# A change to a kernel

A Trainium2 kernel in raw Bass. Each change is traced through the code before it is run; then its result is given, and at the end why.

## The inputs

From the reference program:

~~~python
D_MODEL = 1024
BATCH = 1
SEQ = 256
DEPTH = 2
N_MIXERS = 2
HEAD_DIM = 64
N_HEADS = D_MODEL // HEAD_DIM
N_KV = 4
GQA = N_HEADS // N_KV
ROT_DIM = HEAD_DIM // 4
ROPE_THETA = 500000.0
NORM_EPS = 1e-6
Q_W = N_HEADS * HEAD_DIM
KV_W = N_KV * HEAD_DIM
CMP_LEN = 32
CMP_STRIDE = 16
CMP_HID = 4 * HEAD_DIM
SEL_BLOCK = 64
SEL_COUNT = 8
WINDOW = 256
NSA_Q_BLOCK = 32
NSA_IN = 2 * Q_W + 6 * KV_W + 3 * N_HEADS
MOBA_BLOCK = 256
MOBA_TOPK = 3
MOBA_Q_BLOCK = 8
MOBA_IN = 2 * Q_W + 2 * KV_W
N_A = (DEPTH + 1) // 2
N_B = DEPTH // 2
DEPTH_2 = 1
FFN_HIDDEN = 2816
FFN_RESIDUAL_WEIGHT = 0.5
MLA_HEADS = 8
MLA_NOPE_DIM = 64
MLA_ROPE_DIM = 32
MLA_V_DIM = 64
Q_LORA_RANK = 192
KV_LORA_RANK = 128
ROPE_THETA_2 = 10000.0
MAX_POS_OFFSET = 1024
FOX_HEADS = 8
FOX_HEAD_DIM = 64
FOX_WIDTH = FOX_HEADS * FOX_HEAD_DIM
FOX_BF_MIN = 1.0
FOX_BF_MAX = 6.0
MLA_WIDTH = MLA_HEADS * MLA_V_DIM
Q_BLOCK = 128
RMS_EPS = 1e-6
IN_WIDTH = sum(IN_SPLIT_SIZES)
_drawn_inputs = setup_inputs
def setup_inputs(seed=0):
    out = dict(first_inputs(seed))
    for name, value in second_inputs(seed + 1).items():
        if name != "x":
            out[name + "_2"] = value
    return out
def setup_inputs(seed=0):
    import zlib
    import numpy as np
    out = dict(_drawn_inputs(seed))
    spreads = {}
    factors = {'norm_g': 8.0,
     'ada_b': 5.153,
     'nsa_q_norm': 8.0,
     'nsa_k_norm': 8.0,
     'nsa_cmp_pe': 7.2,
     'nsa_cmp_b1': 8.0,
     'nsa_gate_b': 8.0,
     'moba_q_norm': 8.0,
     'moba_k_norm': 8.0,
     'ffn1_norm_2': 6.582,
     'mix_norm_2': 8.0,
     'mla_q_lat_norm_2': 8.0,
     'mla_kv_lat_norm_2': 22.754,
     'mla_q_nope_gain_2': 22.884,
     'mla_q_rope_gain_2': 27.446,
     'mla_k_nope_gain_2': 21.895,
     'mla_k_rope_gain_2': 32.736,
     'fox_q_gain_2': 8.0,
     'fox_k_gain_2': 8.0,
     'b_gate_2': 64.0,
     'ffn2_norm_2': 25.868}
    for name, (base, spread) in spreads.items():
        noise = np.random.default_rng([zlib.crc32(name.encode()), seed]).standard_normal(out[name].shape)
        drawn = base * np.exp(spread * noise) if base else spread * noise
        out[name] = __import__('jax').numpy.asarray(drawn.astype(out[name].dtype))
    for name, factor in factors.items():
        out[name] = (out[name] * factor).astype(out[name].dtype)
    return out
~~~

## The kernel

This version passes the check below. Parts that the changes do not touch are left out, as marked.

~~~python
import numpy as np
import concourse.bass as bass
from concourse import mybir
from concourse.alu_op_type import AluOpType as ALU
from contextlib import ExitStack
F32, F32R, I32 = mybir.dt.float32, mybir.dt.float32r, mybir.dt.int32
ACT = mybir.ActivationFunctionType
AX = mybir.AxisListType
P = 128
D = 1024
S = 256
TT = S // P
KT = D // P
HD = 64
NH, NKV = 16, 4
# ... lines 16 to 21 left out
CJ = CMP_LEN // 2
# ... lines 23 to 30 left out
Z_FIRST = 5
NRAW, NSPLIT = 7, 4
HALVES = (slice(0, 64), slice(64, 128))
# ... lines 34 to 52 left out
    heads = one("nsa_q0") + one("cmp_w1_0", CJ, 256, False) + one("nsa_q1")
    heads += one("nsa_gate", KT, P) + one("cmp_w1_1", CJ, 256, False)
    nsa = (in_turn(one("nsa_z0") + one("nsa_z1"), a[:8]) + a[8:14] + out[0:1] + a[14:18] + out[1:2] + a[18:22]
           + out[2:3] + a[22:] + out[4:6] + out[3:4] + out[6:])
    moba = in_turn(b[:3], z[Z_FIRST:]) + b[3:] + out2[0:3] + out2[4:5] + out2[3:4] + out2[5:]
# ... lines 58 to 68 left out
    units, at = [], 0
# ... lines 70 to 74 left out
    at, out = 0, {}
# ... lines 76 to 109 left out
class Signal:
# ... lines 111 to 117 left out
    def at(self, key=0):
        return self.sem, self.values[key] if self.counted else 0
    def now(self):
        return self.sem, self.n
# ... lines 122 to 124 left out
    def wait_ge(self, sem, value):
        if self.met.get(sem.name, 0) < value:
            self.eng.wait_ge(sem, value)
            self.met[sem.name] = value
class Rehearsal:
    def then_inc(self, sem, by):
        return self
    def wait_ge(self, sem, value):
        return self
# ... lines 134 to 138 left out
def program(nc, wts, cols_d, rows_d, const_d, pos_d, gate_bias_d, x_d, out_d):
    units, _ = unit_list()
    of, size = {}, {}
# ... lines 142 to 147 left out
    with ctx:
        def sb(name, shape, dt=F32, on=ctx):
            return on.enter_context(nc.sbuf_tensor(name, shape, dt))
        signals = []
        def signal(name, by=1):
            signals.append(Signal(ctx.enter_context(nc.semaphore(name)), by))
            return signals[-1]
        raw = [sb(f"w_raw{i}", [P, UNIT]) for i in range(NRAW)]
        w_hi = [sb(f"w_hi{i}", [P, UNIT], F32R) for i in range(NSPLIT)]
# ... lines 157 to 162 stand in the diff
        pos = sb("pos", [P, NANG], I32)
        cond = sb("cond", [P, KT])
        stats = sb("stats", [P, 1012])
# ... lines 166 to 172 left out
        cs1, sn1 = (sb(n, [P, TT + 1, 2, 8]) for n in ("cs1", "sn1"))
        cs2, sn2 = (sb(n, [P, TT, 2, 16]) for n in ("cs2", "sn2"))
        turn_of = {name: (n, *(sb(f"{name}_{k}", [P, TT, 2, n // 2]) for k in ("cos", "sin")))
# ... lines 176 to 182 stand in the diff
        table = lambda z, t: z[:, t, :, :].rearrange("p a f -> p (a f)")
        bcast = lambda a, shape: a.to_broadcast(shape)
        ident, ones = con("ident"), con("ones")
# ... lines 186 to 195 left out
        mix = ExitStack()
        tokq = sb("tokq", [P, TT, 1024], on=mix)
        qs = sb("qs", [P, NH, S], F32R, on=mix)
        kh, kl = (sb(n, [P, NKV, 2, S], F32R, on=mix) for n in ("kh", "kl"))
        tokv = sb("tokv", [P, TT, 8, HD + 2], on=mix)
        zs = sb("zs", [P, 16, S], on=mix)
        soft_t = [sb(f"soft_t{i}", [P, 6 * P], on=mix) for i in range(2)]
        mx = sb("mx", [P, TT, NH, 2], F32R, on=mix)
# ... lines 204 to 206 left out
        kc2 = sb("kc2", [P, 2, HD], on=mix)
        kc_hl = sb("kc_hl", [P, 2, P], F32R, on=mix)
        factors = sb("factors", [P, TT, 3, NH], on=mix)
        parts_of_o = sb("parts_of_o", [P, TT, 2, 3, HD], on=mix)
        vc = sb("vc", [P, NKV, HD], on=mix)
        gated = sb("gated", [P, 2, S], on=mix)
        gate_lin = gated[:, 0, :]
# ... lines 214 to 220 stand in the diff
        mix.close()
        ffn1 = ExitStack()
        ffn_a = {1: [sb(f"a1_{n}", [P, FT, S], F32R, on=ffn1) for n in ("hi", "lo")]}
# ... lines 224 to 243 left out
        ffn_a[2] = [sb(f"a2_{n}", [P, FT, S], F32R, on=ffn2) for n in ("hi", "lo")]
# ... lines 245 to 256 left out
        rounded, rested, streamed = (signal(n) for n in ("w_rounded", "w_rested", "w_streamed"))
        dve_step, act_step, pool_step = (signal(n) for n in ("dve_step", "act_step", "pool_step"))
        masks_done = signal("masks_done")
        filled, zeroed, cond_done, turns_reduced, cos_reduced, sin_done, cos_done, tables_done = (
# ... lines 261 to 263 left out
        ada_scaled, ada_summed, ada_mac, ada_turned, ada_cols, ada_done, gate_row_done = (
# ... lines 265 to 270 left out
        hn_copied, hn_squared, hn_summed, hn_power, hn_scaled, hn_roped, heads_turned, heads_placed, mix_placed = (
            signal(n) for n in ("hn_copied", "hn_squared", "hn_summed", "hn_power", "hn_scaled", "hn_roped",
                                "heads_turned", "heads_placed", "mix_placed"))
        parity_even, parity_odd, tokens_paired, flat_done, cmp_used, gelu_done, cmp_down, kc_squared, kc_normed = (
            signal(n) for n in ("parity_even", "parity_odd", "tokens_paired", "flat_done", "cmp_used", "gelu_done",
                                "cmp_down", "kc_squared", "kc_normed"))
        kc_power, kc_doubled, kc_turned, kc_placed, vc_done, c_scored, c_masked, c_shifted, c_exped = (
            signal(n) for n in ("kc_power", "kc_doubled", "kc_turned", "kc_placed", "vc_done", "c_scored", "c_masked",
                                "c_shifted", "c_exped"))
        c_turned, pc_done, kc_rounded = signal("c_turned"), signal("pc_done"), signal("kc_rounded")
# ... lines 281 to 288 stand in the diff
            signal(n) for n in ("o_gated", "o_rounded", "o_rested", "o_evicted", "o_summed", "o_turned",
                                "heads_rounded"))
        y_gated, x_added, silu_done, act_done, a_rounded, a_rested = (
            signal(n) for n in ("y_gated", "x_added", "silu_done", "act_done", "a_rounded", "a_rested"))
        ffn_gated, ffn_upped, rs_spread, ffn_rowed = (
            signal(n) for n in ("ffn_gated", "ffn_upped", "rs_spread", "ffn_rowed"))
# ... lines 295 to 302 left out
        heads = lambda z, tt, w: z[:, tt, 0:8 * w].rearrange("p (h d) -> p h d", d=w)
# ... lines 304 to 329 left out
        fillings, slots = {"nsa": [], "moba": []}, {"nsa": [], "moba": []}
        for s, per, branches, order in (("nsa", 2, slice(0, 2), (6, 2, 3, 4)), ("moba", 4, slice(0, 1), (6, 7, 4, 5))):
            nb = branches.stop
            for n in range(3 * NH // per):
# ... lines 334 to 336 left out
                fillings[s].append(dict(
                    t=t, bank=bank, all=banks[bank][:, :].rearrange("p (g n) -> p g n", n=wd), last=h0 + nh - 1,
                    mx=mx[:, t, h0:h0 + nh, :].rearrange("p h b -> p (h b)") if nb > 1 else mx[:, t, h0:h0 + nh, 0],
                    items=[(banks[bank][:, j * nb * wd:(j + 1) * nb * wd].rearrange("p (b n) -> p b n", b=nb),
# ... lines 341 to 350 left out
        def last_filling(s, h):
            return (s, 3 * (h // (2 if s == "nsa" else 4)) + 2)
        def values_of(s):
            n = 3 if s == "nsa" else 2
            return [banks[b][:, 0:2 * n * (HD + 2)].rearrange("p (a b d) -> p a b d", a=2, b=n) for b in (7, 1)]
        def turned_items(e_):
# ... lines 357 to 362 stand in the diff
            return [dict(q=lambda t, h=h: q2_t[0:w, h, t * P:(t + 1) * P], k=lambda n, h=h: k2_t[0:w, h, 0:n],
                         v=lambda j, h=h: tokv2[:, j, v0 + h // 2 * P:v0 + (h // 2 + 1) * P], scale=scale,
                         out=o_acc[:, (h % 2) * S:(h % 2 + 1) * S],
                         close=kt0 + h // 2 if h % 2 else None, st=[stat(TT) for _ in range(4)])
# ... lines 367 to 378 left out
        def tensor(e):
            w = Lane(e)
            def linear(name, pair, lhs, ready, tokens_out, free, k0=0, late=lambda k: [], between=None):
                hi, lo = lhs
                kts, n = size[name]
                pb, k = pairs[pair], 0
                for j, u in enumerate(of[name]):
# ... lines 386 to 394 left out
                    for t in range(TT if tokens_out else 0):
# ... lines 396 to 402 left out
                        mm.then_inc(*streamed((u, t)))
# ... lines 404 to 414 left out
                    if not tokens_out:
                        mm.then_inc(*streamed((u, 1)))
# ... lines 417 to 475 left out
            def k_turns(name, br, bank, free):
# ... lines 477 to 479 left out
                turn(bank, [((g2 * TT + tt) * P, tokk[:, tt, br * S + g2 * P:br * S + (g2 + 1) * P])
                            for g2 in range(2) for tt in range(TT)]).then_inc(*heads_turned((name, br)))
# ... lines 482 to 519 left out
            def maxima_scores(s, n, free):
# ... lines 521 to 523 left out
                w.wait_ge(*heads_placed.at((f"{s}_q{f['last'] // 8}", f["last"] % 8 // 4)))
                w.wait_ge(*heads_placed.at(("nsa_kskw", 1) if s == "nsa" else ("moba_kv", 0)))
# ... lines 526 to 528 left out
                for j, (o, q, k) in enumerate(f["items"]):
                    mm = e.matmul(o, q, k, start=f["t"] == 1 and j == 0, stop=f["t"] == 0 and j == len(f["items"]) - 1,
                                  skip_group_check=True)
                if f["t"] == 1:
                    mm = e.matmul(f["all"][:, :, P:S], unit_r[:, :], mask, start=False, stop=True,
                                  skip_group_check=True)
                mm.then_inc(*m_scored((s, n)))
            def filling_free(s, n, first):
                for m in range(n - 1, -1, -1):
                    if fillings[s][m]["bank"] == fillings[s][n]["bank"] and n not in first:
                        return m_reduced.at((s, m))
                return first[n]
            def turned_scores(s, i, x, free):
# ... lines 542 to 557 stand in the diff
                def values(i, x):
                    it, p = slots[s][i]["items"][x], soft_t[x]
                    w.wait_ge(*exped.at((s, i, x, 1)))
                    for at in v_ready[:2 if s == "nsa" and x == 0 else None]:
                        w.wait_ge(*at)
                    v = [tokv[:, j, it["v"], 0:HD + 1] for j in range(TT)]
# ... lines 564 to 594 left out
            def attention(s, items, pt, qk_ready, v_ready, bank_free, o_free, hook):
                n = len(items)
                for i in range(n + 5):
                    hook(i, 0)
                    if i < n:
# ... lines 600 to 604 left out
                        e.matmul(bank[:, P:3 * P], it["q"](1), it["k"](S), start=True,
                                 stop=True).then_inc(*scored((s, i)))
# ... lines 607 to 753 left out
                    tile_products(f"nsa_out{half}", j, t, 1 + half, (o_hi, o_lo), lambda k, _: o_two("nsa")(k))
# ... lines 755 to 759 left out
            tile_turns(0, [ada_cols.at(9), o_evicted.at(("nsa", 7))])
# ... lines 761 to 764 left out
                        tile_turns(1, [y_gated.at(("nsa", 1, 0)), y_gated.at(("nsa", 1, 1))])
# ... lines 766 to 915 left out
        def scalar(e):
# ... lines 917 to 929 left out
            def copy(out, src, **more):
                return e.activation(out, src, ACT.Copy, **more)
# ... lines 932 to 962 left out
            def norm_rounds(i, kps=range(KT // 2), scale=None):
                for kp in kps:
                    k = 2 * kp
                    for kk in range(2):
                        w.wait_ge(*cols_in.at())
                        w.wait_ge(*x_turned.at((i, kp)))
                        copy(h_hi[:, k + kk, :], turned_x(i, kp)[:, kk * S:(kk + 1) * S],
                             scale=scale[:, k + kk:k + kk + 1]).then_inc(*h_rounded((i, k + kk)))
            def head_squares(name, *after):
# ... lines 972 to 975 left out
                for tt in range(TT):
                    w.wait_ge(*streamed.at((of[name][-1], tt)))
# ... lines 978 to 982 left out
            def head_copies(name, *after):
# ... lines 984 to 988 left out
                for tt in range(TT):
                    w.wait_ge(*streamed.at((of[name][-1], tt)))
                    copy(dst(tt), by_head(h["pair"][tt][:, 0:c], d)).then_inc(*hn_copied((name, tt)))
            def copied_squares(name, *after):
# ... lines 993 to 997 left out
                for tt in range(TT):
                    w.wait_ge(*(keys_copied if name == "mla_kn" else hn_copied).at((name, tt)))
                    e.activation(by_head(squares[:, tt, 0:c], d), dst(tt), ACT.Square,
                                 scale=d ** -0.5).then_inc(*hn_squared((name, tt)))
            def q_places(name, gain, p2, bank):
                h = int(name[-1]) * 8 + 4 * p2
                w.wait_ge(*cols_in.at())
                w.wait_ge(*heads_turned.at((name, p2)))
                for i, here in enumerate(HALVES):
                    copy(qs[here, h:h + 4, :].rearrange("p (k i) s -> p i k s", i=2)[:, i, :, :],
                         bank[here, :].rearrange("p (k s) -> p k s", k=2),
                         scale=col(gain)[here, :]).then_inc(*heads_rounded((name, p2, i)))
            def k_places(name, gain, br, bank):
                w.wait_ge(*heads_turned.at((name, br)))
                for i, here in enumerate(HALVES):
                    for there in HALVES:
                        copy(kh[there, :, br, :].rearrange("p (k i) s -> p i k s", i=2)[:, i, :, :],
                             bank[here, :].rearrange("p (k s) -> p k s", k=2),
                             scale=col(gain)[here, :]).then_inc(*heads_rounded((name, br, i)))
            def scale_chunk(c, j):
# ... lines 1018 to 1020 left out
                for kk in range(units[u][2]):
# ... lines 1022 to 1025 left out
                    copy(ada_acc[c % 2][:, :] if k == 0 else src, src,
                         scale=cond[:, k:k + 1]).then_inc(*ada_scaled((c, k)))
            def z_half(name, pair, i):
                v = tmp[i]
                w.wait_ge(*streamed.at((of[name][-1], i if name.startswith("moba") else 1)))
                if i == 0:
                    w.wait_ge(*dve_free_tmp(name))
                e.activation(v[:, :], pairs[pair][i][:, :], ACT.Tanh, scale=0.5).then_inc(*z_tanh((name, i)))
# ... lines 1034 to 1046 stand in the diff
                    for x in range(2 if i < n else 0):
                        if i:
                            w.wait_ge(*valued.at((s, i - 1, x)))
                        w.wait_ge(*scored.at((s, i, x, 0)))
                        e.activation(soft_t[x][:, 0:2 * S], banks[4 + x][:, :], ACT.Exp,
                                     scale=HD ** -0.5).then_inc(*exped((s, i, x, 0)))
                        w.wait_ge(*scored.at((s, i, x, 1)))
                        e.activation(soft_t[x][:, 2 * S:3 * S], banks[6][:, x * S:(x + 1) * S], ACT.Exp,
                                     scale=HD ** -0.5).then_inc(*exped((s, i, x, 1)))
                    hook(i, 0)
                    pr = slots[s][i - 2]["close"] if 0 <= i - 2 < n else None
                    if pr is not None:
                        w.wait_ge(*(o_gated if s == "nsa" else o_turned).at((s, pr)))
                        src = gated[:, :, :] if s == "nsa" else banks[0][:, :].rearrange("p (k s) -> p k s", k=2)
                        copy(o_hi[:, 2 * pr:2 * pr + 2, :], src).then_inc(*o_rounded((s, pr)))
                    hook(i, 1)
            def attention(s, items, sm, pt, hook):
                n = len(items)
                for i in range(n + 6):
                    hook(i, 0)
                    if 0 <= i - 6 < n and items[i - 6]["close"] is not None:
                        pr = items[i - 6]["close"]
                        w.wait_ge(*valued.at((s, i - 6)))
                        for here, o in zip(HALVES, o_half):
                            copy(o2_hi[here, pr, :], o).then_inc(*o_rounded((s, pr)))
                    if 0 <= i - 4 < n:
# ... lines 1073 to 1076 left out
                        copy(pt[j % 2][:, :], banks[6][:, 0:3 * P]).then_inc(*p_copied((s, j)))
                    hook(i, 1)
                    if 0 <= i - 1 < n:
                        j = i - 1
                        m, it = sm[j % 4], items[j]
# ... lines 1082 to 1106 left out
            rounds(of["nsa_kskw"][1], 0)
            rounds(of["nsa_kcvc"][2], 0)
            rounds(of["nsa_kcvc"][3], 0)
            norm_spreads((2, 3))
            rounds(of["nsa_kcvc"][2])
            rounds(of["nsa_kcvc"][3])
# ... lines 1113 to 1119 stand in the diff
                w.wait_ge(*parity_even.at(tt))
                copy(by_parity[:, tt, :, 1, :], by_head(pairs[0][tt][:, :], HD),
                     scale=con("parity")[:, 1:2]).then_inc(*parity_odd(tt))
            for u in of["nsa_kskw"]:
                rounds(u)
            head_squares("nsa_kskw", squared.at((0, 1, 1)))
# ... lines 1126 to 1135 left out
            def gelu(i):
                w.wait_ge(*cmp_used.at(of[f"cmp_w1_{i}"][-1]))
                w.wait_ge(*zeroed.at(0))
# ... lines 1139 to 1153 left out
            for j, u in enumerate(of["cmp_w1_1"]):
# ... lines 1155 to 1158 left out
                if j == 2:
                    w.wait_ge(*kc_turned.at())
                    copy(kc_hl[:, 0, :], banks[5][:, 0:P]).then_inc(*kc_rounded())
            gelu(1)
            w.wait_ge(*gate_biased.at())
            e.activation(gate_lin[:, :], gate_lin[:, :], ACT.Tanh, scale=0.5).then_inc(*gate_tanh())
            for j, u in enumerate(of["nsa_vsvw"]):
                rounds(u)
                if j == 1:
                    w.wait_ge(*cmp_down.at(1))
                    w.wait_ge(*zeroed.at(2))
                    for g in range(NKV):
                        gs = slice(g * CPAD, (g + 1) * CPAD)
                        copy(vc[gs, g, :], banks[6][gs, 0:HD]).then_inc(*vc_done(g))
# ... lines 1173 to 1177 left out
            for tt in range(TT):
                w.wait_ge(*streamed.at((of["nsa_vsvw"][-1], tt)))
                copy(tokv[:, tt, :, 0:HD], by_head(pairs[1][tt][:, :], HD)).then_inc(*v_done(("nsa", tt)))
# ... lines 1181 to 1185 left out
            def compressed_weights(tt):
                w.wait_ge(*c_shifted.at(tt))
                dst = scr[:, tt, 512:1024].rearrange("p (r g a n) -> p g r a n", r=4, g=2, a=2)
                for gp in range(2):
                    e.activation(dst[:, gp, :, :, :],
                                 scr[:, tt, gp * S:(gp + 1) * S].rearrange("p (r a n) -> p r a n", r=4, a=2),
                                 ACT.Exp, scale=HD ** -0.5).then_inc(*c_exped((tt, gp)))
            def compressed_copy(tt, bank):
                w.wait_ge(*c_turned.at(tt))
                copy(pc_t[:, :, tt * P:(tt + 1) * P],
                     bank[:, :].rearrange("p (r t) -> p r t", r=4)).then_inc(*pc_done(tt))
            for j, u in enumerate(of["nsa_z1"]):
                rounds(u, 4)
                if j == 0:
# ... lines 1200 to 1207 stand in the diff
                    compressed_weights(1)
                    compressed_copy(0, banks[1])
            def nsa_hook(i, step):
                if step == 0 and i == 0:
                    compressed_copy(1, banks[0])
                    z_half("nsa_z1", 1, 0)
# ... lines 1214 to 1222 left out
            def tile_scales(t):
                w.wait_ge(*norm_power.at((1, t)))
                w.wait_ge(*c_turned.at(1))
                for j in range(2):
                    half = slice(j * 512, (j + 1) * 512)
                    copy(scr[:, t, half], x[:, t, half], scale=norm_rs[1][:, t:t + 1]).then_inc(*x_scaled((1, j, t)))
            def tile_round(t, kp):
                k, here = 2 * kp, slice(t * P, (t + 1) * P)
# ... lines 1231 to 1262 left out
            for tt in range(TT):
                w.wait_ge(*streamed.at((of["moba_kv"][-1], tt)))
                copy(tokv[:, tt, 0:NKV, 0:HD], by_head(pairs[1][tt][:, S:2 * S], HD)).then_inc(*v_done(("moba", tt)))
# ... lines 1266 to 1274 left out
            for j, u in enumerate(of["moba_z1"]):
                rounds(u)
                if j == 0:
# ... lines 1278 to 1285 stand in the diff
                if step == 0 and i == 0:
                    z_half("moba_z1", 1, 0)
                    z_half("moba_z1", 1, 1)
# ... lines 1289 to 1298 left out
            def feed_forward(f, i, p0):
# ... lines 1300 to 1304 left out
                def act_rounds(n):
                    w.wait_ge(*act_done.at((f, n)))
                    copy(a_hi[:, 2 * n:2 * n + 2, :], ffn_v[f][n % 2][:, :, :]).then_inc(*a_rounded((f, n)))
# ... lines 1308 to 1326 left out
            for tt in range(TT):
                w.wait_ge(*streamed.at((of["mix_lat"][-1], tt)))
                w.wait_ge(*norm_power.at(3))
                copy(lat[:, tt, :], pairs[0][tt][:, 0:LAT], scale=norm_rs[3][:, tt:tt + 1]).then_inc(*lat_in(tt))
# ... lines 1331 to 1336 left out
            for j, u in enumerate(of["fox_q"]):
                rounds(u)
                if j == 1:
# ... lines 1340 to 1342 left out
                    w.wait_ge(*act_step.now())
# ... lines 1344 to 1421 left out
        def vector(e):
# ... lines 1423 to 1522 left out
            def z_products(name, j, pair, i):
                k = j * 4 + 2 * i
                dst = zs[:, k:k + 2, :].rearrange("p k t -> p (k t)")
                if name.startswith("moba"):
                    dst = z_tok[:, i, j * 512:(j + 1) * 512]
# ... lines 1528 to 1530 left out
            def residual(s, names, p0, scale, *after, norm=None):
                for at in after:
                    w.wait_ge(*at)
                for j, name in enumerate(names):
# ... lines 1535 to 1538 left out
                    for tt in range(TT):
                        o, b = x[:, tt, j * 512:(j + 1) * 512], pairs[p0[j]][tt]
                        w.wait_ge(*streamed.at((of[name][-1], tt)))
# ... lines 1542 to 1548 left out
                        else:
                            e.scalar_tensor_tensor(o, b[:, :], scale, o, ALU.mult,
                                                   ALU.add).then_inc(*x_added((s, j, tt)))
            def maxima(s, *ns):
                for n in ns:
# ... lines 1554 to 1559 stand in the diff
                    h = slots[s][i]["items"][0]["heads"][0]
                    w.wait_ge(*valued.at((s, i, 1)))
                    if s == "nsa":
# ... lines 1563 to 1573 left out
                        for t in range(TT):
                            last = e.tensor_tensor(parts_of_o[:, t, :, :, :], ov[t][:, :, :, 0:HD],
                                                   bcast(f[t].unsqueeze(3), [P, 2, 3, HD]), ALU.mult)
                            last.then_inc(*o_evicted((s, i), (s, i, t)))
# ... lines 1578 to 1582 left out
                    else:
                        for t in range(TT):
                            step(e.reciprocal(pair_factors[:, t, :, :], ov[t][:, :, :, HD]))
                        stepped()
                        for t in range(TT):
                            last = e.tensor_tensor(
# ... lines 1589 to 1608 stand in the diff
                            o = otok[:, :, gate * S:(gate + 1) * S]
                            w.wait_ge(*o_evicted.at((s, i - 1)))
                            w.wait_ge(*z_done.at((f"{s}_z{gate // 2}", 1)))
# ... lines 1612 to 1626 left out
            def attention(s, items, sm, hook):
                n, mask = len(items), con("causal")
                w.wait_ge(*const_in.at())
                for i in range(n + 6):
# ... lines 1631 to 1636 left out
                    if 0 <= i - 1 < n:
                        j = i - 1
                        it, bank, m = items[j], banks[4 + j % 2], sm[j % 4]
                        mx, ng, _, _ = it["st"]
                        w.wait_ge(*scored.at((s, j)))
# ... lines 1642 to 1645 left out
                        e.tensor_tensor_reduce(m[:, P:3 * P], bank[:, P:3 * P], mask, 1.0, -3e38, ALU.add, ALU.max,
                                               mx[:, 1:2]).then_inc(*masked((s, j)))
# ... lines 1648 to 1651 left out
                    if 0 <= i - 1 < n:
                        w.wait_ge(*masked.at((s, j)))
                        e.tensor_scalar(ng, mx, -it["scale"], None, ALU.mult).then_inc(*shifted((s, j)))
                    if 0 <= i - 2 < n:
                        j = i - 2
                        it, m = items[j], sm[j % 4]
# ... lines 1658 to 1663 left out
            def q_rests(name, gain, p2, bank):
                h = int(name[-1]) * 8 + 4 * p2
                for i, here in enumerate(HALVES):
                    hi, lo = (qs[z, h:h + 4, :].rearrange("p (k i) s -> p i k s", i=2)[:, i, :, :]
                              for z in (here, HALVES[1 - i]))
                    w.wait_ge(*heads_rounded.at((name, p2, i)))
                    e.scalar_tensor_tensor(lo, bank[here, :].rearrange("p (k s) -> p k s", k=2), col(gain)[here, :],
# ... lines 1671 to 1679 stand in the diff
                w.wait_ge(*pos_in.at())
                w.wait_ge(*const_in.at())
                step(e.tensor_copy(ang[:, :], pos[:, :]))
# ... lines 1683 to 1702 left out
            def rotation_tables():
# ... lines 1704 to 1713 left out
                for name, (n, cos_g, sin_g) in turn_of.items():
                    cs, sn = (cs2, sn2) if n == MR else (cs1, sn1)
                    for i in range(2):
                        for src, dst, j in ((cs, cos_g, i), (sn, sin_g, 1 - i)):
                            g = row(name)[:, j * (n // 2):(j + 1) * (n // 2)].unsqueeze(1)
                            last = e.tensor_tensor(dst[:, :, i, :], src[:, 0:TT, i, :], bcast(g, [P, TT, n // 2]),
                                                   ALU.mult)
                            last.then_inc(*tables_done(0))
# ... lines 1722 to 1814 left out
            def compressed_shift(tt):
# ... lines 1816 to 1819 left out
                for m in range(2):
                    for i in range(2):
# ... lines 1822 to 1826 left out
                        last = e.tensor_tensor(sv[:, hs, :], b, other, ALU.add)
                        if m and i:
                            last.then_inc(*c_masked(tt))
# ... lines 1830 to 1857 left out
            for j, u in enumerate(of["nsa_z1"]):
                rests(u, 4)
# ... lines 1860 to 1865 stand in the diff
                    compressed_shift(j)
                if j == 3:
# ... lines 1868 to 1889 left out
            def half_gated(j, tt):
                w.wait_ge(*streamed.at((of[f"nsa_out{j}"][-1], tt)))
# ... lines 1892 to 1898 left out
                e.tensor_tensor(o, o, tmp[tt][:, :], ALU.add).then_inc(*x_added(("nsa", j, tt)))
# ... lines 1900 to 1978 left out
            for j, u in enumerate(of["moba_z1"]):
                rests(u)
                if j == 0:
# ... lines 1982 to 1987 stand in the diff
                    z_products("moba_z1", 1, 1, 0)
                    z_products("moba_z1", 1, 1, 1)
# ... lines 1990 to 2001 left out
            def feed_forward(f, i, p0):
                a_hi, a_lo = ffn_a[f]
                def scaled(n):
                    banks_, row_ = pairs[(p0 + n) % 2], bcast(rs_row[i][:, :].unsqueeze(1), [P, 2, S])
                    w.wait_ge(*streamed.at((of[f"ffn{f}_up{n}"][-1], 1)))
# ... lines 2007 to 2044 left out
            w.wait_ge(*streamed.at((of["ffn1_down1"][-1], 1)))
# ... lines 2046 to 2156 left out
            for j in range(2):
# ... lines 2158 to 2162 left out
                for i in range(2):
                    k = 4 * j + 2 * i
                    w.wait_ge(*streamed.at((of[f"br_mla{j}"][-1], 1)))
# ... lines 2166 to 2179 left out
        def gpsimd(e):
# ... lines 2181 to 2183 left out
            def stepped():
                w.wait_ge(*pool_step.now())
# ... lines 2186 to 2217 left out
            def sum_chunk(c, j):
                u = of[f"ada{c // 6}_{c % 6}"][j]
                acc = ada_acc[c % 2][:, :]
                for kk in range(units[u][2]):
                    k = units[u][1] + kk
                    w.wait_ge(*ada_scaled.at((c, k)))
                    if k > 1:
                        w.wait_ge(*ada_summed.at((c, k - 1)))
                    if k:
                        e.tensor_tensor(acc, acc, raw[u % NRAW][:, kk * 512:(kk + 1) * 512],
# ... lines 2228 to 2235 stand in the diff
            head_power("nsa_q0")
            head_ropes("nsa_kskw", 1)
            power(kc_rs, kc_ms, kc_power(), kc_squared.at())
            head_ropes("nsa_q0", 0)
            rope(kc2[:, 0:1, 0:16], table(cs1, TT), table(sn1, TT), 1, 16, hn_roped, "kc", kc_normed.at())
            e.tensor_copy(kc2[:, 1, :], kc2[:, 0, :]).then_inc(*kc_doubled())
            head_ropes("nsa_q0", 1)
            head_power("nsa_q1")
            head_ropes("nsa_q1")
# ... lines 2245 to 2250 stand in the diff
                                ALU.pow).then_inc(*norm_power((1, t)))
            head_power("moba_q0")
            head_ropes("moba_q0", 0)
            head_power("moba_q1")
            head_ropes("moba_q0", 1)
            head_power("moba_kv")
# ... lines 2257 to 2262 left out
            w.wait_ge(*streamed.at((of["ffn1_down1"][-1], 1)))
# ... lines 2264 to 2273 left out
            def fox_tails(name, src, one, sums):
                for tt in range(TT):
                    v, cu = heads(src, tt, FK), decay[:, 2, tt, :].unsqueeze(2)
                    w.wait_ge(*sums_done.at())
                    w.wait_ge(*streamed.at((of["ffn1_down1"][-1], 1)))
# ... lines 2279 to 2291 left out
            for tt in range(TT):
                k1 = lat[:, tt, QL + KVL:QL + KVL + MR].unsqueeze(1)
                w.wait_ge(*kr_done.at(tt))
                w.wait_ge(*heads_turned.at(("fox_k", 6)))
                e.tensor_copy(heads(tokk2, tt, MQ)[:, :, MN:MQ],
                              bcast(k1, [P, MH, MR])).then_inc(*kr_spread(tt))
            head_ropes("mla_qr")
            norm(4)
        def sync(e):
            w = Lane(e)
            def fetch(u):
                _, _, m, n, _, _, at = units[u]
                if u >= NRAW:
                    v = u - NRAW
                    name, k, m0 = units[v][0], units[v][1], units[v][2]
                    if v in place:
                        w.wait_ge(*rested.at(v))
                    elif name.startswith("ada"):
                        c = int(name[3]) * 6 + int(name[5])
                        if c < 4 and k // m0 in direct[c]:
                            w.wait_ge(*ada_direct.at(v))
                        else:
                            w.wait_ge(*(ada_mac if c < 4 else ada_summed).at((c, k + m0 - 1)))
# ... lines 2315 to 2320 stand in the diff
            e.dma_start(x[:, :, :], x_d.rearrange("o (t p) d -> p (o t) d", p=P)).then_inc(*x_in())
            e.dma_start(const[:, 0:2 * P], const_d[:, 0:2 * P]).then_inc(*eye_in())
            for u in range(of["ada0_2"][0], of["nsa_kcvc"][2]):
                fetch(u)
            e.dma_start(const[:, 2 * P:NCONST], const_d[:, 2 * P:NCONST]).then_inc(*const_in())
            for u in range(of["nsa_kcvc"][2], of["nsa_q0"][0]):
                fetch(u)
# ... lines 2328 to 2338 stand in the diff
                for tt in range(TT):
                    half = slice(j * 512, (j + 1) * 512)
# ... lines 2341 to 2343 left out
        for engine in (tensor, scalar, vector, gpsimd, sync):
# ... lines 2345 to 2401 left out
    units, total = unit_list()
    mats = chunk_arrays(a)
    out = np.empty((P, total), np.float32)
    for name, k, m, n, _, _, at in units:
        part = mats[name][k * P:(k + m) * P]
# ... lines 2407 to 2427 left out
    ones = lambda n: np.ones(n, np.float32)
# ... lines 2429 to 2451 left out
    at = np.arange(NKV)[:, None] * CPAD + np.arange(NCMP)[None, :]
# ... lines 2453 to 2469 left out
~~~

## The check

Each version is built for the chip and then run in the instruction-level simulator with its race detector on. The run must end, and the outputs must be finite and agree with the reference within bounds. A version can fail by a data race, a semaphore race, a deadlock, NaN or inf, wrong values, a read of memory that it has not written, or a refusal by the build. The simulator fills memory that was never written with NaN and refuses most reads of bytes that still belong to an earlier tile.

## Change 1, to the kernel above

~~~diff
--- before.py
+++ after.py
@@ -157,6 +157,9 @@
         w_lo = [sb(f"w_lo{i}", [P, UNIT], F32R) for i in range(NSPLIT)]
         x = sb("x", [P, TT, D])
         ada = sb("ada", [P, 2, 3 * KT])
+        doubles = ExitStack()
+        qm = sb("qm", [P, NH, S], F32R, on=doubles)
+        doubles.close()
         h_hi, h_lo = (sb(n, [P, KT, S], F32R) for n in ("h_hi", "h_lo"))
         scr = sb("scr", [P, TT, D])
         cols, rows, const = sb("cols", [P, NCOLS]), sb("rows", [P, NROWS]), sb("const", [P, NCONST])
@@ -176,7 +179,7 @@
                    for name, n in (("nsa_q", ROT), ("nsa_ks", ROT), ("nsa_kw", ROT), ("moba_q", ROT),
                                    ("moba_k", ROT), ("mla_qr", MR))}
         ada_acc = [sb(f"ada_acc{i}", [P, 512]) for i in range(2)]
-        unit_r, minus_r, mask_r = (sb(n, [P, P], F32R) for n in ("unit_r", "minus_r", "mask_r"))
+        unit_r, mask_r = (sb(n, [P, P], F32R) for n in ("unit_r", "mask_r"))
         col = lambda n: cols[:, COLS[n][0]:COLS[n][1]]
         row = lambda n: rows[:, ROWS[n][0]:ROWS[n][1]]
         con = lambda n: const[:, CONST[n][0]:CONST[n][1]]
@@ -214,7 +217,7 @@
         keys = ExitStack()
         tokk = sb("tokk", [P, TT, 512], on=keys)
         keys.close()
-        shifts = [sb(f"shifts{x_}", [P, 2, TT, P], F32R, on=mix) for x_ in range(2)]
+        qm_first = sb("qm_first", [P, 4, S], F32R, on=mix)
         pc_t = zs[:, 8:8 + NKV, :]
         z_tok = zs[:, 0:8, :].rearrange("p (t k) s -> p t (k s)", t=TT)
         o_hi, o_lo = (qs[:, :, :].rearrange("p (k i) s -> p i k s", i=2)[:, i, :, :] for i in range(2))
@@ -281,8 +284,9 @@
         gate_biased, gate_tanh, gates_turned, gates_done, z_tanh, z_done, v_done = (
             signal(n) for n in ("gate_biased", "gate_tanh", "gates_turned", "gates_done", "z_tanh", "z_done",
                                 "v_done"))
-        m_scored, m_reduced, shift_done, shift_first = (
-            signal(n) for n in ("m_scored", "m_reduced", "shift_done", "shift_first"))
+        m_scored, m_reduced, mx_spread, kl_signed = (
+            signal(n) for n in ("m_scored", "m_reduced", "mx_spread", "kl_signed"))
+        doubled = [signal(f"doubled{i}", 16) for i in range(3)]
         scored, masked, shifted, exped, divided, p_turned, p_copied, valued = (
             signal(n) for n in ("scored", "masked", "shifted", "exped", "divided", "p_turned", "p_copied", "valued"))
         o_gated, o_rounded, o_rested, o_evicted, o_summed, o_turned, heads_rounded = (
@@ -357,6 +361,8 @@
             return (banks[4 + e_][:, :].rearrange("p (a s) -> p a s", a=2),
                     banks[6][:, e_ * S:(e_ + 1) * S].rearrange("p (a s) -> p a s", a=2))
         mx_read = mx[:, :, :, :].bitcast(F32)
+        def doubles_of(h):
+            return qm_first[:, h:4, :] if h < 4 else qm[:, h:NH, :]
         pair_factors = stat(4 * TT).rearrange("p (t a b) -> p t a b", t=TT, a=2)
         otok = tokq
         def head_items(w, scale, v0, kt0):
@@ -542,16 +548,15 @@
                 it = slots[s][i]["items"][x]
                 (ha, hb), (g, br) = it["heads"], it["keys"]
                 oa, ob = turned_items(x)
-                w.wait_ge(*(shift_done if i else shift_first).at((s, i, x)))
+                for at in (kl_signed.at(s), doubled[min(ha // 4, 2)].at((s, 1)), mx_spread.at((s, ha // 4))):
+                    w.wait_ge(*at)
                 for j, o in enumerate((oa, ob)):
                     for at in free[j]:
                         w.wait_ge(*at)
-                    for m, k in enumerate((kh, kl)):
-                        e.matmul(o, k[:, g, br, j * P:(j + 1) * P], qs[:, ha:hb + 1:2, j * P:S], start=m == 0, stop=False,
-                                 skip_group_check=True)
+                    for m, (k, q) in enumerate(((kh, qs[:, ha:hb + 1:2, j * P:S]),
+                                                (kl, doubles_of(ha)[:, 0:3:2, j * P:S]))):
+                        e.matmul(o, k[:, g, br, j * P:(j + 1) * P], q, start=m == 0, stop=False, skip_group_check=True)
                     e.matmul(o[:, :, 0:P], mask_r[:, :], bcast(unit_r[:, :].unsqueeze(1), [P, 2, P]), start=False,
-                             stop=False, skip_group_check=True)
-                    e.matmul(o, minus_r[:, :], shifts[x][:, :, j:TT, :].rearrange("p a t q -> p a (t q)"), start=False,
                              stop=True, skip_group_check=True).then_inc(*scored((s, i, x, j)))
             def pair_attention(s, v_ready, bank_free, hook):
                 n, ov = len(slots[s]), values_of(s)
@@ -1034,13 +1039,6 @@
             def dve_free_tmp(name):
                 return {"nsa_z0": h_rested.at((0, KT - 1)), "nsa_z1": z_done.at(("nsa_z0", 1)),
                         "moba_z0": h_rested.at((1, KT - 1, 1)), "moba_z1": z_done.at(("moba_z0", 1))}[name]
-            def first_shifts(s):
-                for x_, it in enumerate(slots[s][0]["items"]):
-                    w.wait_ge(*m_reduced.at(last_filling(s, it["heads"][1])))
-                    for a, h in enumerate(it["heads"]):
-                        for t in range(TT):
-                            last = copy(shifts[x_][:, a, t, :], ident, scale=mx_read[:, t, h, it["mx"]:it["mx"] + 1])
-                    last.then_inc(*shift_first((s, 0, x_)))
             def pair_attention(s, hook):
                 n = len(slots[s])
                 for i in range(n + 3):
@@ -1113,7 +1111,6 @@
             w.wait_ge(*eye_in.at())
             w.wait_ge(*const_in.at())
             copy(unit_r[:, :], ident)
-            copy(minus_r[:, :], ones, scale=-1.0)
             copy(mask_r[:, :], con("causal")[:, P:S]).then_inc(*masks_done())
             for tt in range(TT):
                 w.wait_ge(*streamed.at((of["nsa_kcvc"][-1], tt)))
@@ -1200,8 +1197,6 @@
                     z_half("nsa_z0", 0, 0)
                     z_half("nsa_z0", 0, 1)
                 scale_chunk(5, j)
-                if j == 1:
-                    first_shifts("nsa")
                 if j == 2:
                     compressed_weights(0)
                 if j == 3:
@@ -1278,8 +1273,6 @@
                     k_places("moba_kv", "moba_k", 0, banks[7])
                     z_half("moba_z0", 0, 0)
                     z_half("moba_z0", 0, 1)
-                if j == 2:
-                    first_shifts("moba")
                 if j > 0:
                     scale_chunk(10, j - 1)
             def moba_hook(i, step):
@@ -1554,6 +1547,19 @@
                     f = fillings[s][n]
                     w.wait_ge(*m_scored.at((s, n)))
                     e.reduce_max(f["mx"], f["all"], AX.X).then_inc(*m_reduced((s, n)))
+            def spread_maxima(s, g):
+                w.wait_ge(*m_reduced.at(last_filling(s, 4 * g + 3)))
+                if g:
+                    w.wait_ge(*streamed.at((of[f"{s}_z1"][-1], 1)))
+                rows_ = 32 if s == "nsa" else 64
+                for i in range(P // rows_):
+                    here = slice(rows_ * i, rows_ * i + rows_)
+                    for br in range(2 if s == "nsa" else 1):
+                        there = slice(HD + rows_ * br, HD + rows_ * br + rows_)
+                        o = doubles_of(4 * g)[there, 0:4, :].rearrange("p h (t c) -> p t h c", t=TT)[:, :, :, here]
+                        e.tensor_tensor(o, bcast(ident[here, here].unsqueeze(1).unsqueeze(1), [rows_, TT, 4, rows_]),
+                                        bcast(mx_read[here, :, 4 * g:4 * g + 4, br].unsqueeze(3), [rows_, TT, 4, rows_]),
+                                        ALU.mult).then_inc(*mx_spread((s, g)))
             def pair_attention(s, hook):
                 n, ov = len(slots[s]), values_of(s)
                 def evict(i):
@@ -1589,20 +1595,14 @@
                                 otok[:, t, h * HD:(h + 4) * HD].rearrange("p (a b d) -> p a b d", a=2, b=2),
                                 ov[t][:, :, :, 0:HD], bcast(pair_factors[:, t, :, :].unsqueeze(3), [P, 2, 2, HD]), ALU.mult)
                             last.then_inc(*o_evicted((s, i), (s, i, t)))
-                def shift(i, x_):
-                    it = slots[s][i]["items"][x_]
-                    (ha, hb), m = it["heads"], it["mx"]
-                    w.wait_ge(*m_reduced.at(last_filling(s, hb)))
-                    w.wait_ge(*scored.at((s, i - 1, x_, 1)))
-                    e.tensor_tensor(shifts[x_][:, :, :, :], bcast(ident.unsqueeze(1).unsqueeze(1), [P, 2, TT, P]),
-                                    bcast(mx_read[:, :, ha:hb + 1:2, m].rearrange("p t a -> p a t").unsqueeze(3),
-                                          [P, 2, TT, P]), ALU.mult).then_inc(*shift_done((s, i, x_)))
                 for i in range(n + 3):
                     pr = slots[s][i - 2]["close"] if 0 <= i - 2 < n else None
                     if 0 < i <= n:
                         evict(i - 1)
-                    for x_ in range(2 if i + 1 < n else 0):
-                        shift(i + 1, x_)
+                    if s == "nsa" and i in (0, 2, 4):
+                        spread_maxima(s, i // 2 + 1)
+                    if s == "moba" and i < 3:
+                        spread_maxima(s, i + 1)
                     if 0 < i <= n:
                         gate = slots[s][i - 1]["close"]
                         if s == "moba":
@@ -1671,9 +1671,9 @@
                                            hi.bitcast(F32), ALU.mult, ALU.subtract).then_inc(*heads_placed((name, p2)))
             def k_rests(name, gain, br, bank):
                 for i, here in enumerate(HALVES):
-                    hi, lo = (z[here, :, br, :].rearrange("p (k i) s -> p i k s", i=2)[:, i, :, :] for z in (kh, kl))
+                    hi, lo = (z[at, :, br, :].rearrange("p (k i) s -> p i k s", i=2)[:, i, :, :]
+                              for z, at in ((kh, here), (kl, HALVES[0])))
                     w.wait_ge(*heads_rounded.at((name, br, i)))
-                    w.wait_ge(*zeroed.at(4))
                     e.scalar_tensor_tensor(lo, bank[here, :].rearrange("p (k s) -> p k s", k=2), col(gain)[here, :],
                                            hi.bitcast(F32), ALU.mult, ALU.subtract).then_inc(*heads_placed((name, br)))
             def rotation_angles():
@@ -1860,6 +1860,8 @@
                 if j == 0:
                     z_products("nsa_z0", 0, 0, 0)
                     z_products("nsa_z0", 0, 0, 1)
+                if j == 2:
+                    spread_maxima("nsa", 0)
                 if j < 3:
                     maxima("nsa", 12 + 2 * j, 13 + 2 * j)
                 if j < 2:
@@ -1982,6 +1984,8 @@
                     k_rests("moba_kv", "moba_k", 0, banks[7])
                     z_products("moba_z0", 0, 0, 0)
                     z_products("moba_z0", 0, 0, 1)
+                if j == 2:
+                    spread_maxima("moba", 0)
                 maxima("moba", *range(max(4 * j - 4, 0), 4 * j))
             def moba_hook(i, step_):
                 if step_ == 0 and i == 1:
@@ -2228,8 +2232,13 @@
                                         ALU.add).then_inc(*ada_summed((c, k)))
             e.memset(minus_half, -0.5).then_inc(*filled())
             for i, (z, v) in enumerate(((hid[:, :, :, :, :], 0.0), (tokv[:, 0, :, HD:], 1.0), (vc[:, :, :], 0.0),
-                                       (tokv[:, 1, :, HD:], 1.0), (kl[:, :, :, :].bitcast(F32), 0.0))):
+                                       (tokv[:, 1, :, HD:], 1.0))):
                 e.memset(z, v).then_inc(*zeroed(i))
+            w.wait_ge(*zeroed.at(3))
+            for i in range(4):
+                e.memset(kl[HD + 32 * (i // 2):HD + 32 * (i // 2) + 32, :, i % 2, :].bitcast(F32),
+                         -1.0 if i // 2 == i % 2 else 0.0).then_inc(*kl_signed("nsa"))
+                w.wait_ge(*kl_signed.now())
             norm(0)
             head_power("nsa_kskw")
             head_ropes("nsa_kskw", 0)
@@ -2245,6 +2254,10 @@
             for c in range(4, 10):
                 for j in range(4):
                     sum_chunk(c, j)
+            w.wait_ge(*ada_summed.at((9, KT - 1)))
+            w.wait_ge(*scored.at(("nsa", 7, 1, 1)))
+            e.memset(kl[HD + 32:P, :, 0, :].bitcast(F32), -1.0).then_inc(*kl_signed("moba"))
+            w.wait_ge(*kl_signed.at("moba"))
             for t in range(TT):
                 w.wait_ge(*norm_mean.at((1, t)))
                 e.tensor_tensor(norm_rs[1][:, t:t + 1], norm_ms[1][:, t:t + 1], minus_half[:, 0:1],
@@ -2315,6 +2328,15 @@
                     else:
                         w.wait_ge(*cmp_used.at(v))
                 e.dma_start(raw[u % NRAW][:, 0:m * n], wts[:, at:at + m * n]).then_inc(*fetched[u % NRAW](u))
+            def double(s, part):
+                w.wait_ge(*heads_rounded.at((f"{s}_q{part // 2}", 1 if part else 0, 1)))
+                if part:
+                    w.wait_ge(*streamed.at((of[f"{s}_z1"][-1], 1)))
+                for i, here in enumerate(HALVES):
+                    a, b = (i, 4) if part == 0 else (4 + i, 8) if part == 1 else (8 + i, NH)
+                    dst = qm if part else qm_first
+                    e.dma_start(dst[0:HD, a:b:2, :].bitcast(F32), qs[here, a:b:2, :].bitcast(F32)).then_inc(
+                        *doubled[part]((s, i)))
             e.dma_start(cols[:, :], cols_d).then_inc(*cols_in())
             for u in range(of["ada0_2"][0]):
                 fetch(u)
@@ -2328,11 +2350,27 @@
             e.dma_start(pos[:, :], pos_d).then_inc(*pos_in())
             e.dma_start(rows[:, :], rows_d.to_broadcast([P, NROWS])).then_inc(*rows_in())
             e.dma_start(gate_row[:, :], gate_bias_d[0:1, :].to_broadcast([P, D])).then_inc(*bias0_in())
-            for u in range(of["nsa_q0"][0], of["moba_z0"][0]):
+            first, rest = of["nsa_z0"][0] + 7, of["nsa_z1"][-1] + 8
+            for u in range(of["nsa_q0"][0], first):
+                fetch(u)
+            double("nsa", 0)
+            for u in range(first, rest):
+                fetch(u)
+            double("nsa", 1)
+            double("nsa", 2)
+            for u in range(rest, of["moba_z0"][0]):
                 fetch(u)
             w.wait_ge(*y_gated.at(("nsa", 1, 1)))
             e.dma_start(gate_row[:, :], gate_bias_d[1:2, :].to_broadcast([P, D])).then_inc(*bias1_in())
-            for u in range(of["moba_z0"][0], len(units)):
+            first, rest = of["moba_z1"][0] + 7, of["moba_z1"][-1] + 8
+            for u in range(of["moba_z0"][0], first):
+                fetch(u)
+            double("moba", 0)
+            for u in range(first, rest):
+                fetch(u)
+            double("moba", 1)
+            double("moba", 2)
+            for u in range(rest, len(units)):
                 fetch(u)
             rows_of = out_d.rearrange("o (t p) d -> p (o t) d", p=P)
             for j in range(2):
~~~

### Trace

1. The hunks in order.
   - `qm` [P,16,256] is opened and closed before `h_hi, h_lo`.
   - `minus_r` goes.
   - `shifts` becomes `qm_first`, placed after `keys.close()`.
   - Signals `shift_done, shift_first` become `mx_spread, kl_signed, doubled[0..2]`.
   - `doubles_of` is added.
   - `turned_scores` reads `kl` against the doubles and drops the `minus_r` matmul.
   - Scalar loses `first_shifts` (two calls) and the `minus_r` copy.
   - Vector gains `spread_maxima` and loses `shift`.
   - `k_rests` writes `kl` rows 0:64 only.
   - Vector calls `spread_maxima(s, 0)` at j == 2 of both z1 loops.
   - Gpsimd fills `kl` rows 64:128 and refills rows 96:128 for moba.
   - Sync gains `double` and split fetch ranges.

2. Space. `qm` is 16*256*4 = 16384 bytes per partition, and `h_hi` plus `h_lo` are 2*8*256*4 = 16384. The peak does not grow. `shifts` was 2*2048 bytes and `qm_first` is 4096. `minus_r` returns 512. Space is not a fault.

3. Is the new product right? `q_places` puts q_hi of even heads on rows 0:64 and of odd heads on rows 64:128. `double` with i=0 copies `qs[0:64, a:b:2]` from even a, and with i=1 copies `qs[64:128, ...]` from odd a, both to rows 0:64. `k_rests` now puts k_lo on rows 0:64 for both parities. Rows 0:64 therefore give k_lo*q_hi, and `kh` on both halves against `qs` gives k_hi*(q_hi+q_lo). The sum matches the old one.

4. Is the maximum subtracted? For nsa, `spread_maxima` writes row 64+32*br+r, column 32i+c, with delta(r,c)*mx[32i+r]. The memsets give -1 at (i//2, i%2) = (0,0) and (1,1), so rows 64:96 serve br 0 and rows 96:128 serve br 1. The sum is -mx for each query. For moba the rows are 64 wide; rows 64:96 of br 0 are already -1, and the refill sets rows 96:128 to -1. Head indices: `doubles_of(1)[:, 0:3:2]` gives 1 and 3; `doubles_of(13)` gives 13 and 15. The values hold.

5. Are the operands legal? Both SBUF inputs of the new `tensor_tensor` start at `here`, the same quadrant, which matters because the Trainium skill's VectorE page warns of a hang when they differ. Output starts are 64 or 96. There are three free dimensions, as in the removed `shift`. Gpsimd touches only SBUF. The DMAs step partitions only in dim 0 and bitcast both sides to F32, so no cast arises.

6. Semaphore of the DMAs. `doubled[part]` gets 16 from each of two DMAs, and the waits are only on `(s, 1)`: 32 for nsa, 64 for moba. Moba's DMAs are issued after nsa's scores through the y_gated wait. A full count means both landed, so no partial count is trusted.

7. `qm` over `h_hi/h_lo`. Parts 1 and 2 wait `streamed.at((of[f"{s}_z1"][-1], 1))`, and `spread_maxima` does the same for g > 0. Those mark the last reader of h before attention. The next h writes wait for `x_turned((1, ...))`, a PE product issued after attention; matmuls complete in program order. Ordered.

8. Is `qs` overwritten by `o_hi` before its DMA reads it? `o_hi[:, 2*pr:2*pr+2]` covers heads 4pr and 4pr+2, after the slots of group pr. Those slots waited for `doubled[min(ha // 4, 2)]`. Closed.

9. Maxima availability. nsa g=0 needs filling 5 at j=2, and by j=1 DVE has reached 15. g=1 needs 11, g=2 needs 17 (reached at j=2). g=3 needs 23 at i=4; those maxima lie in lines left out. The removed shift needed filling 23 at i=5, so the wait moves one trip earlier; whether the hook at i=4 matters is not shown. Moba g=0 needs 2 and j=1 reduced 0..3; g=1..3 need 5, 8, 11, and j=3 reaches 11. Fine there.

10. Does gpsimd's new wait block anything? `scored.at(("nsa", 7, 1, 1))` comes after all of chunks 4 to 9 and before `norm_rs[1]`, which is needed only after attention. The `kl` rows 96:128 write is after the last nsa score. `k_rests` touches other rows. No cycle shows.

11. `qm_first` lies on `tokk`: tokk is 2*512*4 = 4096 bytes, closed just before. Who orders the first write of each mixer after the last read of `tokk`? Old code: `first_shifts("moba")` stood at j == 2 of the z1 loop, after `k_places("moba_kv", ...)` at j == 0, which waits `heads_turned.at((name, br))`, the PE's read of `tokk` in `k_turns`. The new vector write at j == 2 follows `k_rests` and is ordered too. The DMA write is another matter.

12. nsa DMA. `double("nsa", 0)` waits `heads_rounded(nsa_q0, 0, 1)`. Gpsimd ropes nsa_kskw tile 0, then 1, then nsa_q0 tile 0, so q0's turn follows both key ropes. The PE position of the key turns is left out, but scalar's and gpsimd's order fit keys first.

13. moba DMA. `double("moba", 0)` waits `heads_rounded.at(("moba_q0", 0, 1))` and has no part-0 wait besides. Gpsimd here runs `head_ropes("moba_q0", 0)`, `head_power("moba_q1")`, `head_ropes("moba_q0", 1)`, and only then `head_power("moba_kv")`. So q0's heads 0:4 can be turned and rounded before the moba keys are even roped in `tokk`. The only other gate is the fetch order: the last fetch before it is u = z1[0]+6, v = z1[0]-1, whose release is `rested` or an ada sum. That unit's round and rest need no key turn: scalar runs `k_places` after `rounds(z1[0])`, and vector runs `k_rests` after `rests(z1[0])`. With four split slots, rounding unit z1[0]-1 implies only streaming of z1[0]-5.

14. Consequence. The DMA writes `qm_first[0:64, 0:4:2]` and the odd heads, covering all 4096 bytes of rows 0:64. These are the bytes of `tokk` that gpsimd ropes and the PE transposes for moba_kv. The two wait chains do not meet in the printed code. The exact PE place of moba's `k_turns` is left out; an early place before z0 would order it, but the key power comes late and `k_places` sits at z1 j == 0, which points to a turn around the end of z0.

15. Weighing. Arithmetic, space, operand rules and the h alias all hold. The wait lost with `first_shifts` on the key turn is not replaced on the sync queue, so the likeliest outcome is a race report between the part-0 doubling DMA of moba and the accesses to `tokk`. Below that rank the unseen maxima 18 to 23 at i=4 (a possible deadlock). The forecast is a data race, with uncertainty from the hidden PE order.

Verdict before the run: it fails with a data race (chance of passing: 38 in 100).

### Result

The version failed with a data race.

~~~text
RaceCondition: Single-core race (core 0)
WRITE(qm_first) without proper synchronization with prior op READ(tokk) which is Pool instruction #128, but this WRITE is only synchronized with Pool instructions through #117. The current op is SDMA packets on HWDGE queue of SP (qSPDynamicHW) engines 0,1,2,3,4,5,6,7,8,9,10,11,12,13,14,15 (#122 on engine 0).
Prior Instruction I-10110 :  PL TensorTensor wait:S[hn_scaled]>=13 out=[dt.float32@rope_tmp0_set:[[256, 128], [1, 64]]] in=[dt.float32@tokk_set:[[1024, 128], [64, 4], [1, 16]], dt.float32@moba_k_cos_set:[[32, 128], [0, 4], [1, 16]]] op=AluOpType.mult  update:S[pool_step]++1
Current Instruction I-10473 :  SP DMACopy wait:S[heads_rounded]>=18 out=[dt.float32@qm_first_set:[[1024, 64], [512, 2], [1, 256]]] in=[dt.float32@qs_set:[[4096, 64], [512, 2], [1, 256]]] queue=qSPDynamicHW mode=Copy oob_is_err=True cce_op=AluOpType.bypass single_packet=False ant_dge_precooked=False  update:S[doubled0]+=16
~~~

## Trying a fix

Step 13 found it: the moba part-0 DMA into `qm_first` (`heads_rounded>=18`) is ordered after Pool only to #117, while Pool #128 still reads `tokk` beneath it. Supply the `moba_kv` turn on sync. The nsa copy came earlier without a report.

~~~diff
--- before.py
+++ after.py
@@ -2330,4 +2330,6 @@
                 e.dma_start(raw[u % NRAW][:, 0:m * n], wts[:, at:at + m * n]).then_inc(*fetched[u % NRAW](u))
             def double(s, part):
+                if s == "moba" and part == 0:
+                    w.wait_ge(*heads_turned.at(("moba_kv", 0)))
                 w.wait_ge(*heads_rounded.at((f"{s}_q{part // 2}", 1 if part else 0, 1)))
                 if part:
~~~

The PE turn of `moba_kv` follows the Pool rope and is the last visible use of `tokk`, so its count should order both ahead of the DMA. Deadlock looks unlikely: scalar's `k_places` already awaits that turn after `rounds(z1[0])`, and sync has by then fetched through z1[0]+6. No bytes are added. The risk left is a fault in the later moba doubles or scores, which the stopped run may not have reached. Chance of passing: 77 in 100.

The patched version passed the check.

The run confirms that the added wait closes the race and deadlocks nothing in the simulator; the patched version was not run on a chip. It cures the fault: part 0 of moba now follows the PE turn of the keys, giving up the DMA's overlap with the key ropes. `double("nsa", 0)` still has no explicit key wait. Its order, likely made in left-out lines, could be stated the same way with `("nsa_kskw", 1)`.

## Why change 1 failed

The rule comes from the message: a write on another queue needs synchronization with the prior read of those bytes. A wait that proves the DMA's source ready, here the rounded query heads, proves its destination free only if its chain of waits also covers the last accesses there, and moba's does not. The Trainium skill's architecture overview also calls unsynced concurrent access to one memory a real hazard.

Before the change, scalar's `first_shifts("moba")` made the first write there, in queue order behind `k_places` and its wait for the key turn. The sync queue has no such predecessor.

A chip could be harmed: an early DMA would put query values where keys are still being roped, or key results could overwrite the doubles. Whether timing would expose it is not run.

The trace in hindsight. The forecast was right, and step 13 decided it. Step 14 named both the Pool ropes and the PE transposes; the message names the Pool read.

Step 10 holds as a statement of Pool's program order: the added line `w.wait_ge(*scored.at(("nsa", 7, 1, 1)))` stands after the sums of chunks 4 to 9 and before the write of `norm_rs[1]`. It says nothing of when the score itself runs against those chunks. The patched version keeps this wait too, so it causes no deadlock in the simulator.

Steps 9, 12 and 14 leaned on left-out lines. The patched version leaves `spread_maxima` and its i=4 wait alone, so step 9's possible deadlock is ruled out in the simulator. It adds nothing to the nsa DMA of step 12, and the run reports no race there.

To carry over. When a buffer placed on closed bytes gains a writer on another queue, check that each such write is ordered after the last reads and writes of the old tensor in every phase, by its own waits or by a chain of them, since a wait on the data being copied need not cover the last users of the bytes being overwritten.
